# A change to a kernel

A Trainium2 kernel in raw Bass. Each change is traced through the code before it is run; then its result is given, and at the end why.

## The inputs

From the reference program:

~~~python
D_MODEL = 1024
BATCH = 1
SEQ = 256
DEPTH = 2
DEC_BATCH = 8
DEC_SEQ = 4
PAST_LEN = 2048
PAGE_SIZE = 128
CHUNK = 128
N_GROUPS_A = 8
D_A = 1024
GROUP_A = D_A // N_GROUPS_A
D_B = 1024
CONV_W = 3
D_PLE = 256
N_KEYS = 128
N_EXPERTS = N_KEYS * N_KEYS
PEER_HEADS = 8
D_QUERY = 256
D_HALF = D_QUERY // 2
TOPK = 16
PEER_BLOCK = 256
EPS = 1e-6
D_IN = 2 * D_A + 3 * D_B + 2 * D_MODEL
kernel_name = 'hybrid_gmlp_shortconv_peer_decoder_step'
_drawn_inputs = setup_inputs
def setup_inputs(seed: int = 0) -> dict:
    key = jax.random.key(seed)
    ks = jax.random.split(key, 32)
    f32 = jnp.float32
    nrm = lambda k, s, sc: (jax.random.normal(k, s, f32) * sc).astype(f32)
    gain = lambda k, s: 1.0 + 0.02 * jax.random.normal(k, s, f32)
    return {
        'x_prompt': nrm(ks[0], (BATCH, SEQ, D_MODEL), 1.0),
        'x_sample': nrm(ks[1], (DEC_BATCH, DEC_SEQ, D_MODEL), 1.0),
        'state_conv': nrm(ks[2], (DEPTH, DEC_BATCH, CONV_W - 1, D_B), 1.0),
        'p_prompt': nrm(ks[3], (DEPTH, BATCH, SEQ, D_PLE), 1.0),
        'p_sample': nrm(ks[4], (DEPTH, DEC_BATCH, DEC_SEQ, D_PLE), 1.0),
        'ln1': gain(ks[5], (DEPTH, D_MODEL)),
        'w_in': nrm(ks[6], (DEPTH, D_MODEL, D_IN), D_MODEL ** -0.5),
        'ln_v': gain(ks[7], (DEPTH, D_A)),
        'w_s': nrm(ks[8], (DEPTH, N_GROUPS_A, CHUNK, CHUNK), CHUNK ** -0.5),
        'b_s': gain(ks[9], (DEPTH, N_GROUPS_A, CHUNK)),
        'conv_w': nrm(ks[10], (DEPTH, CONV_W, D_B), CONV_W ** -0.5),
        'w_a': nrm(ks[11], (DEPTH, D_A, D_MODEL), D_A ** -0.5),
        'w_b': nrm(ks[12], (DEPTH, D_B, D_MODEL), D_B ** -0.5),
        'w_o': nrm(ks[13], (DEPTH, D_MODEL, D_MODEL), D_MODEL ** -0.5),
        'ln2': gain(ks[14], (DEPTH, D_MODEL)),
        'w_q': nrm(ks[15], (DEPTH, D_MODEL, PEER_HEADS * D_QUERY), D_MODEL ** -0.5),
        'k1': nrm(ks[16], (DEPTH, N_KEYS, D_HALF), D_HALF ** -0.5),
        'k2': nrm(ks[17], (DEPTH, N_KEYS, D_HALF), D_HALF ** -0.5),
        'u_tab': nrm(ks[18], (DEPTH, N_EXPERTS, D_MODEL), D_MODEL ** -0.5),
        'v_tab': nrm(ks[19], (DEPTH, N_EXPERTS, D_MODEL), PEER_HEADS ** -0.5),
        'ln3': gain(ks[20], (DEPTH, D_MODEL)),
        'w_pg': nrm(ks[21], (DEPTH, D_MODEL, D_MODEL), D_MODEL ** -0.5),
        'w_ple': nrm(ks[22], (DEPTH, D_PLE, D_MODEL), D_PLE ** -0.5),
        'ln_f': gain(ks[23], (D_MODEL,)),
    }
def setup_inputs(seed=0):
    import zlib
    import numpy as np
    out = dict(_drawn_inputs(seed))
    spreads = {}
    factors = {'ln3': 19.532, 'ln_f': 8.435}
    for name, (base, spread) in spreads.items():
        noise = np.random.default_rng([zlib.crc32(name.encode()), seed]).standard_normal(out[name].shape)
        drawn = base * np.exp(spread * noise) if base else spread * noise
        out[name] = __import__('jax').numpy.asarray(drawn.astype(out[name].dtype))
    for name, factor in factors.items():
        out[name] = (out[name] * factor).astype(out[name].dtype)
    return out
~~~

## The kernel

This version passes the check below. Parts that the changes do not touch are left out, as marked.

~~~python
import concourse.bass as bass
from concourse import mybir
from contextlib import ExitStack
P = 128
DEPTH = 2
D = 1024
C = D // P
SEQ, DEC_B, DEC_S = 256, 8, 4
DEC = DEC_B * DEC_S
T = SEQ + DEC
CHUNK = 128
GROUPS = 8
HEADS = 8
KEYS = 128
TOPK = 16
D_PLE = 256
CP = D_PLE // P
EPS = 1e-6
TILES = SEQ // P
PER_BLOCK = P // DEC
S_BLOCKS = HEADS // PER_BLOCK
BLOCKS = S_BLOCKS + TILES * HEADS
PAIRS = BLOCKS // 2
PICKS = S_BLOCKS * TOPK
RING = 3
N_EXPERTS = KEYS * KEYS
W_SCALE = 32768.0
W_TINY = 2.0 ** -24
EXT = 2 + SEQ + DEC_B * (2 + DEC_S)
SEGS = ["v", "u", "c", "x", "b", "ga", "gb"]
Q_A = 14
Q_B = 16
Q_O = 18
Q_Q = 20
Q_U = 24
Q_V = Q_U + KEYS // 4
Q_PLE = Q_V + KEYS // 4
Q_PG = Q_PLE + 1
QUADS = Q_PG + 2
UNITS = 4 * QUADS
U_MIX = 16
GROUP = 4
N_GROUPS = SEQ // GROUP
PER_QUAD = N_GROUPS // U_MIX
U_ONLY = 3
U_TOP = KEYS // 4 - U_ONLY - U_MIX
N_FINE = 4 * (U_TOP + U_ONLY)
LOWS = KEYS + 1
E_MIX = 4 * (U_TOP + U_ONLY)
EVACS = UNITS - KEYS - 2 * 4
NORMS = 4
SQUARES = 4 * C
V_BANK = [0, 1, 2, 3, 5, 6, 7, 4]
OUT_BANK = [4, 5, 6, 7, 2, 3, 4, 5]
PLE_BANK = [0, 0, 6, 2]
GATE_BANK = [0, 1, 2, 3, 5, 6, 7, 3]
PREPS = 8 * C + CP
T_OPS = 4 * C
HALF = KEYS // 8
X_UNITS = C * T // SEQ
X_UPS = 2 * C
# ... lines 62 to 65 left out
ALU = mybir.AluOpType
ACT = mybir.ActivationFunctionType
AX = mybir.AxisListType
LOWEST = -3.0e38
def hybrid_trunk(nc, stream, u_rows, x_in, pe_in, conv_in, gains_in, ws_in, ws_blk_in, bias_in, keys_in,
                 y_out, conv_out, v_out):
    ctx = ExitStack()
    with ctx:
        def sb(name, shape, dt, where=ctx):
            return where.enter_context(nc.sbuf_tensor(name, shape, dt))
        def sem(name):
            return ctx.enter_context(nc.semaphore(name))
# ... lines 78 to 81 left out
        h_lo = sb("h_lo", [P, C, T], F32R)
        gains = sb("gains", [P, DEPTH, 8, C], F32)
        iota = sb("iota", [P, P], F32)
        ident = sb("ident", [P, P], F32)
# ... lines 86 to 99 left out
        z = sb("z", [P, 7 * C, T], F32, front)
        t_op = sb("t_op", [P, C, T], F32, front)
        b_hi = sb("b_hi", [P, C, T], F32R, front)
        b_lo = sb("b_lo", [P, C, T], F32R, front)
        ext = sb("ext", [P, C, EXT], F32, front)
        root = sb("root", [P, T], F32, front)
        mixer = ExitStack()
        v_tok = sb("v_tok", [P, 3, D], F32, mixer)
# ... lines 108 to 111 left out
        after = sb("after", [P, C, 2 + 2 * DEC_B], F32, mixer)
# ... lines 113 to 149 left out
        ps = ctx.enter_context(nc.psum_tensor("ps", [P, 8, 512], F32))
# ... lines 151 to 153 left out
        def small(at, n):
            return ps[:, 6, at:at + n]
# ... lines 156 to 160 left out
        x_keep = nc.dram_tensor("x_keep", (P, C * T), F32, kind="Internal").ap()
# ... lines 162 to 176 left out
        mixw_ok = sem("mixw_ok")
        pe_got = sem("pe_got")
        keys_got = sem("keys_got")
        kept = sem("kept")
        back = sem("back")
        out_v = sem("out_v")
        out_c = sem("out_c")
        out_y = sem("out_y")
        sq_ok = sem("sq_ok")
        sum_ok = sem("sum_ok")
        ss_ok = sem("ss_ok")
        rt_ok = sem("rt_ok")
        t_ok = sem("t_ok")
        conv_ok = sem("conv_ok")
        op_hi = sem("op_hi")
        op_lo = sem("op_lo")
        plus = sem("plus")
        scaled = sem("scaled")
        sig = sem("sig")
        tr_ok = sem("tr_ok")
        tok_ok = sem("tok_ok")
        s_ok = sem("s_ok")
        s_used = sem("s_used")
        s_sum = sem("s_sum")
        part_hi = sem("part_hi")
        sq_dve = sem("sq_dve")
        sq_last = sem("sq_last")
        x_up = sem("x_up")
        cx_ok = sem("cx_ok")
        after_ok = sem("after_ok")
        tap_ok = [sem(f"tap_ok{k}") for k in range(3)]
        sc_ok = sem("sc_ok")
        sc_in = sem("sc_in")
        top_ok = sem("top_ok")
        ex_ok = sem("ex_ok")
        rt_w = sem("rt_w")
        rT_ok = sem("rT_ok")
        rT_in = sem("rT_in")
        hot_eq = sem("hot_eq")
        hot_up = sem("hot_up")
        hot_low = sem("hot_low")
        g_ok = sem("g_ok")
        g_used = sem("g_used")
        iota_ok = sem("iota_ok")
        au_ok = sem("au_ok")
        ones_ok = sem("ones_ok")
        m_hi = sem("m_hi")
        m_lo = sem("m_lo")
        fold_ok = sem("fold_ok")
        copies_ok = sem("copies_ok")
        xs_ok = sem("xs_ok")
        v_tile = sem("v_tile")
        v_half = sem("v_half")
        v_hi = sem("v_hi")
        v_lo = sem("v_lo")
# ... lines 232 to 236 left out
        ring_used = sem("ring_used")
        dots_ok = sem("dots_ok")
        gelu_s = sem("gelu_s")
        share_ok = sem("share_ok")
        block = ctx.enter_context(nc.Block())
        def flat(ap):
            return ap.rearrange("p a b -> p (a b)")
        def sample(ap):
            return ap.rearrange("p c (b s) -> p c b s", b=DEC_B)
        def unit_ap(tensor, k):
            return tensor[:, bass.ds(k, 1), :].rearrange("p o n -> p (o n)")
        @block.sync
        def _(sp):
            quads = stream.rearrange("(q j) p n -> j q p n", j=4)
            sp.dma_start(gains[:, :, :, :], gains_in).then_inc(gains_got, 16)
            sp.dma_start(raw[:, 0, :], quads[0, 0]).then_inc(raw_in[0], 16)
            for c in range(0, C, 2):
                sp.dma_start(x[:, c:c + 2, :], x_in[:, c:c + 2, :]).then_inc(x_got[c // 2], 16)
            for j in range(1, 4):
                sp.dma_start(raw[:, j, :], quads[j, 0]).then_inc(raw_in[j], 16)
            with sp.Fori(1, DEPTH * QUADS) as q:
                free = [sp.snap(q * 4 + (j - 3)) for j in range(4)]
                for j in range(4):
                    src = quads[j][bass.ds(q, 1)].rearrange("o p n -> (o p) n")
                    sp.wait_ge(lo, free[j])
                    sp.dma_start(raw[:, j, :], src).then_inc(raw_in[j], 16)
            for c in range(0, C, 2):
                sp.wait_ge(t_ok, DEPTH * T_OPS + c + 2)
                sp.dma_start(y_out[:, c:c + 2, :], t_op[:, c:c + 2, :]).then_inc(out_y, 16)
        @block.gpsimd
        def _(pool):
            v_rows = stream.rearrange("k p n -> (k p) n")
            pool.iota(iota[:, :], [[1, P]], base=0, channel_multiplier=0,
                      allow_small_or_imprecise_dtypes=True).then_inc(const_pool, 1)
            pool.wait_ge(const_dve, 3)
            pool.affine_select(ident[:, :], ident[:, :], [[-1, P]], ALU.is_equal, 0.0, base=0,
                               channel_multiplier=1).then_inc(const_pool, 1)
            def sum_chunks(n, direct=0):
                acc = sq[:, 0, :]
                for k in range(1, C - direct):
                    pool.wait_ge(sq_ok, n + k + 1)
                    a = pool.tensor_tensor(acc, acc, sq[:, k, :], ALU.add)
                    if k < C - direct - 1:
                        pool.drain()
                a.then_inc(sum_ok, 1)
            for L in range(DEPTH):
                sum_chunks(L * SQUARES)
                pool.wait_ge(x_up, L * X_UPS + C)
                pool.sem_inc(passed, 1)
                pool.memset(ws_blk[:, :, :], 0.0)
                pool.drain()
                pool.dma_start(ws[:, :, :], ws_in[bass.ds(L, 1)].rearrange("o p g t -> (o p) g t")
                               ).then_inc(mixw_got, 16)
                pool.dma_start(bias[:, :, :], bias_in[bass.ds(L, 1)].rearrange("o p g t -> (o p) g t")).then_inc(mixw_got, 16)
                pool.dma_start(prev[:, :, :, :].rearrange("p c b s -> p (c b s)"),
# ... lines 292 to 306 left out
                sum_chunks(L * SQUARES + C)
                pool.wait_ge(t_ok, L * T_OPS + 2 * C)
                pool.sem_inc(passed, 1)
                pool.dma_start(v_out[bass.ds(L, 1)].rearrange("o p c t -> (o p) c t"),
                               t_op[:, :, SEQ:T]).then_inc(out_v, 16)
                pool.wait_ge(conv_got, L * 32 + 32)
                pool.sem_inc(passed, 1)
# ... lines 314 to 327 left out
                pool.dma_start(conv_out[bass.ds(L, 1)].rearrange("o p c s -> (o p) (c s)"),
                               flat(after[:, :, :])).then_inc(out_c, 16)
                pool.wait_ge(t_ok, L * T_OPS + 3 * C)
                pool.sem_inc(passed, 1)
                pool.dma_start(keys[:, :, :], keys_in[bass.ds(L, 1)].rearrange("o p h k -> (o p) h k")
# ... lines 333 to 340 left out
                def lower(k, lo_col, hi_col):
                    return pool.tensor_tensor(w_lo[:, k % 2, lo_col:hi_col], raw[:, k, lo_col:hi_col],
                                              w_hi[:, k % 2, lo_col:hi_col].bitcast(F32), ALU.subtract)
# ... lines 344 to 349 left out
                def gather(k):
                    table, at = (u_rows, 0) if k < PICKS else (v_rows, 1)
                    if k >= RING:
                        pool.wait_ge(ring_used, L * (2 * PICKS) + (k - RING + 1))
                        pool.sem_inc(passed, 1)
                    pool.indirect_dma_start(ring[k % RING], None, table,
                                            bass.IndirectOffsetOnAxis(ap=rows[:, at, k % PICKS:k % PICKS + 1], axis=0)
                                            ).then_inc(ring_in[k % RING], 16)
                pool.wait_ge(rows_ok, L + 1)
                pool.sem_inc(passed, 1)
                for k in range(RING - 1):
                    gather(k)
                def lower_unit(q, j):
                    pool.wait_ge(hi, L * UNITS + q * 4 + (j + 3))
                    lower((j + 2) % 4, 0, D // 2).then_inc(lo_half, 1)
                    lower((j + 2) % 4, D // 2, D).then_inc(lo, 1)
                with pool.Fori(Q_V - U_MIX, Q_V - 1) as q:
                    for j in range(4):
                        lower_unit(q, j)
                for j in range(3):
                    lower_unit(Q_V - 1, j)
                pool.wait_ge(evac, L * EVACS + (4 + 4 * Q_V))
                pool.sem_inc(passed, 1)
                pool.dma_start(pe_op[:, :, :], pe_in[bass.ds(L, 1)].rearrange("o p c t -> (o p) c t")
                               ).then_inc(pe_got, 16)
                for k in range(RING - 1, 2 * PICKS):
                    gather(k)
                    if k == PICKS:
                        pool.wait_ge(m_lo, L * KEYS + X_UNITS)
                        pool.sem_inc(passed, 1)
                        pool.dma_start(flat(x[:, :, :]), x_keep).then_inc(back, 16)
                pool.drain()
                sum_chunks(L * SQUARES + 3 * C, direct=C // 2)
            pool.wait_ge(out_v, 16 * DEPTH)
            pool.wait_ge(out_c, 16 * DEPTH)
            pool.wait_ge(kept, 16 * DEPTH)
            pool.wait_ge(out_y, 16 * C // 2)
        @block.scalar
        def _(act):
            for _ in range(4):
                act.nop().then_inc(evac, 1)
            act.wait_ge(const_dve, 3)
            def squares(c):
                act.activation(sq[:, c, :], x[:, c, :], ACT.Square).then_inc(sq_ok, 1)
            act.activation(spare[:, :], eps[:, :], ACT.Copy)
            act.wait_ge(raw_in[0], 16)
            act.activation(w_hi[:, 0, :], raw[:, 0, :], ACT.Copy).then_inc(hi, 1)
            act.wait_ge(gains_got, 16)
            for c in range(C):
                act.wait_ge(x_got[c // 2], 16)
                act.activation(h_hi[:, c, :], x[:, c, :], ACT.Copy, scale=gains[:, 0, 0, c:c + 1]).then_inc(op_hi, 1)
            act.wait_ge(raw_in[1], 16)
            act.activation(w_hi[:, 1, :], raw[:, 1, :], ACT.Copy).then_inc(hi, 1)
            for c in range(C):
                squares(c)
            for L in range(DEPTH):
                q0 = L * QUADS
                u0 = L * UNITS
                def split(q, j):
                    act.wait_ge(raw_in[j], (q0 + q) * 16 + 16)
                    act.activation(w_hi[:, j % 2, :], raw[:, j, :], ACT.Copy).then_inc(hi, 1)
                def split_ple(j):
                    act.wait_ge(raw_in[j], (q0 + Q_PLE) * 16 + 16)
                    act.activation(w_hi[:, j % 2, 0:D // 2], raw[:, j, 0:D // 2], ACT.Copy).then_inc(hi, 1)
                def segment(q_first, quads, evacuate):
                    with act.Fori(0, quads) as i:
                        for j in range(4):
                            act.wait_ge(mm, u0 + i * 4 + (4 * q_first + j + 1))
                            evacuate(i, j).then_inc(evac, 1)
                            split(i + (q_first + (j + 2) // 4), (j + 2) % 4)
# ... lines 420 to 435 left out
                def fine_segment(first, quads, beside=None):
                    with act.Fori(first, first + quads) as i:
                        fine_quad(i, beside)
                def bring_table(func):
                    act.activation(spare[:, :], eps[:, :], func)
                def mean_root(n):
                    bring_table(ACT.Sqrt)
                    act.wait_ge(ss_ok, L * NORMS + n)
                    act.activation(root[:, :], ps[:, 4, 0:T], ACT.Sqrt, bias=eps[:, 0:1],
                                   scale=1.0 / D).then_inc(rt_ok, 1)
                def upper(dst, src, scale=1.0):
                    act.activation(dst, src, ACT.Copy, scale=scale).then_inc(op_hi, 1)
                def gain(kind, c):
                    return gains[:, :, :, :].rearrange("p l k c -> p (l k c)")[:, bass.ds(L * (8 * C) + kind * C + c, 1)]
                def emptied(n):
                    act.wait_ge(evac, L * EVACS + (n + 5))
                def to_z(first, func):
                    def evacuate(i, j):
                        return act.activation(unit_ap(z, i * 4 + (first + j)), ps[:, j, 0:T], func)
                    return evacuate
                def step(q, j):
                    act.wait_ge(mm, u0 + q * 4 + (j + 1))
                    split(q + (j + 2) // 4, (j + 2) % 4)
                def gelu(n):
                    emptied(n)
                    return act.activation(unit_ap(z, n), unit_ap(z, n), ACT.Gelu_apprx_tanh)
# ... lines 462 to 470 left out
                with act.Fori(0, 2) as i:
                    for j in range(4):
                        step(i + 2, j)
                        act.wait_ge(t_ok, L * T_OPS + i * 4 + (j + 1))
                        upper(unit_ap(b_hi, i * 4 + j), unit_ap(t_op, i * 4 + j))
                        gelu(i * 4 + (8 + j))
                        act.activation(unit_ap(sq, i * 4 + j), unit_ap(z, i * 4 + j), ACT.Square).then_inc(sq_ok, 1)
# ... lines 478 to 485 left out
                def to_rows(k):
                    act.wait_ge(tr_ok, L * 3 + (k + 1))
                    for half in range(2):
                        rows = P if k < 2 else DEC
                        a = act.activation(v_tok[0:rows, k, half * 512:half * 512 + 512],
                                           ps[0:rows, 4 + (2 * k + half) % 4, :], ACT.Copy)
                    a.then_inc(tok_ok, 1)
# ... lines 493 to 497 left out
                def mixed(c):
                    act.wait_ge(s_used, L * GROUPS + (c + 1))
                    upper(h_hi[:, c, :], z[:, 8 + c, :])
                def first_tap(c):
                    if c == C - 1:
                        act.wait_ge(op_lo, L * PREPS + (2 * C + 1))
                        act.sem_inc(passed, 1)
                    act.wait_ge(cx_ok, L * C + (c + 1))
                    act.activation(conv[:, c, 0:EXT - 2], ext[:, c, 0:EXT - 2], ACT.Copy, scale=taps[:, 0, c:c + 1]
                                   ).then_inc(tap_ok[0], 1)
# ... lines 508 to 529 left out
                with act.Fori(0, 2) as i:
                    for j in range(4):
                        step(i + Q_B, j)
                        act.wait_ge(t_ok, L * T_OPS + i * 4 + (2 * C + j + 1))
                        upper(unit_ap(h_hi, i * 4 + j), unit_ap(t_op, i * 4 + j))
                for c in range(C):
# ... lines 536 to 547 left out
                with act.Fori(0, 2) as i:
                    for j in range(4):
                        step(i + (Q_Q + 1), j)
                        act.wait_ge(t_ok, L * T_OPS + i * 4 + (3 * C + j + 1))
                        upper(unit_ap(h_hi, i * 4 + j), unit_ap(t_op, i * 4 + j))
                for b in range(PER_BLOCK):
# ... lines 554 to 569 left out
                def one_tiles(e, n):
                    return act.activation(mat[:, bass.ds(e, n), :].rearrange("p o t -> p (o t)"),
                                          ones[:, 0:1].to_broadcast([P, n * SEQ]), ACT.Copy)
# ... lines 573 to 581 left out
                def low_halves(g, b, of):
                    act.wait_ge(hot_up, L * N_GROUPS + g + 1)
                    for t in of:
                        act.activation(hots[b][:, 2, t, :], hots[b][:, 0, t, :], ACT.Copy,
                                       scale=routeT[:, 3, bass.ds(g * GROUP + t, 1)]).then_inc(hot_low, 1)
                def mixing_gelu(j):
                    act.activation(ps[:, j, 0:SEQ], ps[:, j, 0:SEQ], ACT.Gelu_apprx_tanh).then_inc(au_ok, 1)
                def mat_upper(e, j):
                    act.activation(h_hi[:, j, 0:SEQ], unit_ap(mat, e), ACT.Copy).then_inc(m_hi, 1)
                def rest_of_ones(u, j):
                    if j == 2:
                        act.wait_ge(rT_in, L + 1)
                        low_halves(0, 0, range(GROUP))
                    one_tiles((u - (E_MIX - 4)) * below + E_MIX, below)
# ... lines 596 to 618 left out
                def expert_quads(first, last):
                    with act.Fori(first, last) as i:
                        for j in range(4):
                            k = (j + 2) % 4
                            act.wait_ge(v_half, L * KEYS + i * 4 + (j + 1))
                            act.wait_ge(raw_in[k], (q0 + i) * 16 + (16 * (Q_V + (j + 2) // 4) + 16))
                            act.activation(w_hi[:, k % 2, 0:D // 2], raw[:, k, 0:D // 2], ACT.Copy).then_inc(v_hi, 1)
                            mat_upper(i * 4 + (j + 3), (j + 3) % 4)
                            act.wait_ge(mm, u0 + i * 4 + (4 * Q_V + j + 1))
                            act.activation(w_hi[:, k % 2, D // 2:D], raw[:, k, D // 2:D], ACT.Copy).then_inc(hi, 1)
# ... lines 629 to 635 left out
                def unit_done(q, j):
                    act.wait_ge(mm, u0 + (q * 4 + j + 1))
                def keep_sum(tile, half):
                    act.activation(v_sum[:, tile, half * 512:half * 512 + 512], ps[:, 4 + 2 * tile + half, :], ACT.Copy,
                                   scale=1.0 / W_SCALE).then_inc(sum_act, 1)
                for j in range(2):
                    act.wait_ge(v_half, L * KEYS + (KEYS - 3 + j))
# ... lines 643 to 657 left out
                def gained(c):
                    act.wait_ge(x_up, L * X_UPS + (C + c + 1))
                    upper(b_hi[:, c, :], x[:, c, :], gain(3, c))
                def keep_ple(j):
                    for k in range(2):
                        a = act.activation(z[:, 2 * j + k, :], ps[:, PLE_BANK[j] + k, 0:T], ACT.Copy)
                    a.then_inc(evac, 1)
                def gate_upper(j):
                    act.wait_ge(raw_in[j], (q0 + Q_PG) * 16 + 16)
                    act.activation(w_hi[:, j, D // 2:D], raw[:, j, D // 2:D], ACT.Copy).then_inc(part_hi, 1)
                def gate_rest(j):
                    unit_done(Q_PLE, j + 2)
                    act.activation(w_hi[:, j, 0:D // 2], raw[:, j, 0:D // 2], ACT.Copy).then_inc(hi, 1)
# ... lines 671 to 691 left out
                def sigmoid(c):
                    act.wait_ge(scaled, L * C + (c + 1))
                    act.activation(ps[:, GATE_BANK[c], 0:T], ps[:, GATE_BANK[c], 0:T], ACT.Sigmoid).then_inc(sig, 1)
                def next_operand(c):
                    act.wait_ge(x_up, L * X_UPS + (2 * C + c + 1))
                    if L < DEPTH - 1:
                        upper(h_hi[:, c, :], x[:, c, :], gain(7, c))
                    squares(c)
                step(Q_PG, 0)
                step(Q_PG, 1)
                mean_root(4)
                step(Q_PG, 2)
                sigmoid(0)
                sigmoid(1)
                next_operand(0)
                step(Q_PG, 3)
                sigmoid(2)
                next_operand(1)
                step(Q_PG + 1, 0)
                sigmoid(3)
                sigmoid(4)
                next_operand(2)
                for c in range(5, C):
                    if c == 5 or L < DEPTH - 1:
                        step(Q_PG + 1, c - 4)
                    sigmoid(c)
                    next_operand(c - 2)
                next_operand(C - 2)
                if L < DEPTH - 1:
                    next_operand(C - 1)
            act.activation(spare[:, :], eps[:, :], ACT.Sqrt)
            act.wait_ge(ss_ok, DEPTH * NORMS + 1)
            act.activation(root[:, :], ps[:, 4, 0:T], ACT.Sqrt, bias=eps[:, 0:1], scale=1.0 / D).then_inc(rt_ok, 1)
        @block.vector
        def _(dve):
            dve.memset(ones[:, :], 1.0).then_inc(const_dve, 1)
            dve.memset(ident[:, :], 1.0).then_inc(const_dve, 1)
            dve.memset(eps[:, :], EPS).then_inc(const_dve, 1)
            for _ in range(2):
                dve.nop().then_inc(g_used, 1)
            dve.wait_ge(gains_got, 16)
            dve.sem_inc(x_up, C)
            def first_lower(j):
                dve.wait_ge(hi, j + 1)
                dve.tensor_tensor(w_lo[:, j, :], raw[:, j, :], w_hi[:, j, :].bitcast(F32),
                                  ALU.subtract).then_inc(lo, 1)
            first_lower(0)
            for c in range(C):
                dve.wait_ge(op_hi, c + 1)
                dve.scalar_tensor_tensor(out=h_lo[:, c, :], in0=x[:, c, :], scalar=gains[:, 0, 0, c:c + 1],
                                         in1=h_hi[:, c, :].bitcast(F32), op0=ALU.mult, op1=ALU.subtract
                                         ).then_inc(op_lo, 1)
            first_lower(1)
            dve.wait_ge(const_pool, 2)
            dve.tensor_tensor(fold[:, :], ident[:, 0:DEC], ident[:, DEC:2 * DEC], ALU.add)
            dve.drain()
            for b in range(2, PER_BLOCK):
                dve.tensor_tensor(fold[:, :], fold[:, :], ident[:, b * DEC:b * DEC + DEC], ALU.add)
                dve.drain()
            dve.memset(row_base[:, 0:1], 0.0)
            dve.memset(row_base[:, 1:2], 4.0 * Q_V * P)
            dve.drain().then_inc(fold_ok, 1)
            for L in range(DEPTH):
                u0 = L * UNITS
                def split(q, j):
                    dve.wait_ge(hi, u0 + q * 4 + (j + 1))
                    dve.tensor_tensor(w_lo[:, j % 2, :], raw[:, j, :], w_hi[:, j % 2, :].bitcast(F32),
                                      ALU.subtract).then_inc(lo, 1)
                def ahead(q, j):
                    split(q + (j + 2) // 4, (j + 2) % 4)
                def segment(q_first, quads):
                    dve.sem_inc(passed, 1)
                    with dve.Fori(0, quads) as i:
                        for j in range(4):
                            ahead(i + q_first, j)
                def gain(kind, c):
                    return gains[:, :, :, :].rearrange("p l k c -> p (l k c)")[:, bass.ds(L * (8 * C) + kind * C + c, 1)]
                def evacuated(quads):
                    dve.wait_ge(evac, L * EVACS + (4 + 4 * quads))
                def inverse_root(n):
                    dve.wait_ge(rt_ok, L * NORMS + n)
                    dve.reciprocal(root[:, :], root[:, :])
                    dve.drain()
                def normalised(kind, c, src):
                    dve.scalar_tensor_tensor(out=unit_ap(t_op, c), in0=unit_ap(src, c), scalar=gain(kind, c),
                                             in1=root[:, :], op0=ALU.mult, op1=ALU.mult).then_inc(t_ok, 1)
                def lower(n, c, hi_of, lo_of, src):
                    dve.wait_ge(op_hi, L * PREPS + n + 1)
                    dve.tensor_tensor(unit_ap(lo_of, c), unit_ap(src, c), unit_ap(hi_of, c).bitcast(F32),
                                      ALU.subtract).then_inc(op_lo, 1)
                def lower_scaled(n, c, kind, hi_of, lo_of):
                    dve.wait_ge(op_hi, L * PREPS + n + 1)
                    dve.scalar_tensor_tensor(out=lo_of[:, c, :], in0=x[:, c, :], scalar=gain(kind, c),
                                             in1=hi_of[:, c, :].bitcast(F32), op0=ALU.mult, op1=ALU.subtract
                                             ).then_inc(op_lo, 1)
                def evacuate(q, j, dst, factor):
                    dve.wait_ge(mm, u0 + q * 4 + (j + 1))
                    dve.tensor_tensor(dst, ps[:, j, 0:T], factor, ALU.mult).then_inc(evac, 1)
                def first_v(n):
                    dve.wait_ge(mm, u0 + (n + 1))
                    dve.tensor_tensor(z[:, n, :], ps[:, V_BANK[n], 0:T], root[:, :], ALU.mult).then_inc(evac, 1)
                for n in range(3):
                    ahead(0, n)
# ... lines 795 to 805 left out
                for i in range(2):
                    for j in range(4):
                        evacuate(i + 2, j, unit_ap(z, i * 4 + (8 + j)), root[:, :])
                        normalised(0, i * 4 + j, x)
                        if i * 4 + j < C - 1:
                            ahead(i + 2, j)
                        lower(i * 4 + (C + j), i * 4 + j, b_hi, b_lo, t_op)
                ahead(3, 3)
                ahead(4, 0)
# ... lines 815 to 822 left out
                def biased(g):
                    dve.wait_ge(s_ok, L * GROUPS + (g + 1))
                    dve.tensor_tensor(ps[:, 4 + g % 4, 0:T], ps[:, 4 + g % 4, 0:T], bias[:, g, :],
                                      ALU.add).then_inc(s_sum, 1)
                def spatial(g):
                    dve.wait_ge(s_sum, L * GROUPS + (g + 1))
                    dve.tensor_tensor(z[:, 8 + g, :], ps[:, 4 + g % 4, 0:T], z[:, 8 + g, :],
                                      ALU.mult).then_inc(s_used, 1)
                def mixed_lower(c):
                    dve.wait_ge(op_hi, L * PREPS + (2 * C + c + 1))
                    dve.tensor_tensor(h_lo[:, c, :], z[:, 8 + c, :], h_hi[:, c, :].bitcast(F32),
                                      ALU.subtract).then_inc(op_lo, 1)
                def tap(k, c):
                    dve.wait_ge(tap_ok[k - 1], L * C + (c + 1))
                    dve.scalar_tensor_tensor(out=conv[:, c, 0:EXT - 2], in0=ext[:, c, k:EXT - 2 + k],
                                             scalar=taps[:, k, c:c + 1], in1=conv[:, c, 0:EXT - 2],
                                             op0=ALU.mult, op1=ALU.add).then_inc(tap_ok[k], 1)
                def conv_gate(c):
                    dve.wait_ge(tap_ok[2], L * C + (c + 1))
                    dve.tensor_tensor(z[:, 32 + c, 0:SEQ], z[:, 32 + c, 0:SEQ], conv[:, c, 0:SEQ], ALU.mult)
                    dve.tensor_tensor(sample(z[:, 32:40, SEQ:T])[:, c, :, :], sample(z[:, 32:40, SEQ:T])[:, c, :, :],
                                      sample(conv[:, :, 2 + SEQ:EXT])[:, c, :, 0:DEC_S], ALU.mult).then_inc(conv_ok, 1)
# ... lines 845 to 884 left out
                with dve.Fori(0, 2) as i:
                    for j in range(4):
                        evacuate(i + Q_B, j, unit_ap(t_op, i * 4 + j), unit_ap(z, i * 4 + (48 + j)))
                        dve.wait_ge(evac, L * EVACS + i * 4 + (4 * Q_B + j + 5))
                        dve.tensor_tensor(unit_ap(t_op, i * 4 + j), unit_ap(t_op, i * 4 + j),
                                          unit_ap(z, i * 4 + (40 + j)), ALU.add).then_inc(t_ok, 1)
                        ahead(i + Q_B, j)
                        lower(i * 4 + (4 * C + j), i * 4 + j, h_hi, h_lo, t_op)
# ... lines 893 to 1009 left out
                def matches(g, b):
                    grid = [P, 2, GROUP, P]
                    dve.tensor_tensor(hots[b][:, 0:2, :, :], iota_ps.unsqueeze(1).unsqueeze(1).to_broadcast(grid),
                                      routeT[:, 0:2, bass.ds(g * GROUP, GROUP)].unsqueeze(3).to_broadcast(grid),
                                      ALU.is_equal).then_inc(hot_eq, 1)
                def shared(g, b):
                    dve.wait_ge(hot_eq, L * N_GROUPS + g + 1)
                    dve.tensor_tensor(hots[b][:, 0, :, :], hots[b][:, 0, :, :],
                                      share_ps[:, bass.ds(g * GROUP, GROUP)].unsqueeze(2).to_broadcast([P, GROUP, P]),
                                      ALU.mult).then_inc(hot_up, 1)
# ... lines 1020 to 1048 left out
                def last_tile():
                    dve.wait_ge(au_ok, (L + 1) * (4 * U_MIX))
                    dve.wait_ge(g_used, (L + 1) * N_GROUPS + 2)
                    tile = mat[:, KEYS - 1, :]
                    dve.tensor_tensor(tile, tile, ps[:, 3, 0:SEQ], ALU.mult).then_inc(evac, 1)
                def mat_lower(e, j):
                    dve.wait_ge(m_hi, L * KEYS + e + 1)
                    dve.tensor_tensor(h_lo[:, j, 0:SEQ], unit_ap(mat, e), h_hi[:, j, 0:SEQ].bitcast(F32),
                                      ALU.subtract).then_inc(m_lo, 1)
# ... lines 1058 to 1068 left out
                def lower_half(u, half, ready, done):
                    k = (u + 2) % 4
                    at = half * (D // 2)
                    ready()
                    dve.tensor_tensor(w_lo[:, k % 2, at:at + D // 2], raw[:, k, at:at + D // 2],
                                      w_hi[:, k % 2, at:at + D // 2].bitcast(F32), ALU.subtract).then_inc(done, 1)
                def first_half(u):
                    lower_half(u, 0, lambda: dve.wait_ge(v_hi, L * (KEYS - 2) + (u + 1)), v_lo)
                def second_half(u):
                    lower_half(u, 1, lambda: dve.wait_ge(hi, u0 + (4 * Q_V + u + 3)), lo)
                def landed(k):
                    before = (2 * PICKS - k % RING + RING - 1) // RING
                    dve.wait_ge(ring_in[k % RING], L * (16 * before) + 16 * (k // RING + 1))
                def dot(k):
                    landed(k)
                    dve.tensor_tensor_reduce(out=ring[k % RING], in0=ring[k % RING], in1=xs[:, :], scale=1.0,
                                             scalar=0.0, op0=ALU.mult, op1=ALU.add, accum_out=act_s[:, k:k + 1]
                                             ).then_inc(ring_used, 1)
                def weighted(k):
                    landed(k)
                    w = act_s[:, k - PICKS:k - PICKS + 1]
                    if k == PICKS:
                        dve.tensor_scalar(acc[:, :], ring[k % RING], w, None, ALU.mult).then_inc(ring_used, 1)
                    else:
                        dve.wait_ge(ring_used, L * (2 * PICKS) + k)
                        dve.scalar_tensor_tensor(out=acc[:, :], in0=ring[k % RING], scalar=w, in1=acc[:, :],
                                                 op0=ALU.mult, op1=ALU.add).then_inc(ring_used, 1)
# ... lines 1096 to 1115 left out
                def ahead_ple(j):
                    dve.wait_ge(hi, u0 + (4 * Q_PLE + j + 1))
                    dve.tensor_tensor(w_lo[:, j % 2, 0:D // 2], raw[:, j, 0:D // 2],
                                      w_hi[:, j % 2, 0:D // 2].bitcast(F32), ALU.subtract).then_inc(lo, 1)
                def add_experts(c):
                    dve.wait_ge(turned, L * C + (c + 1))
                    dve.tensor_tensor(x[:, c, :], x[:, c, :], ps[:, OUT_BANK[c], 0:T], ALU.add).then_inc(x_up, 1)
                def ple_lower(c):
                    lower_scaled(7 * C + CP + c, c, 3, b_hi, b_lo)
# ... lines 1125 to 1147 left out
                def gate_lower(j):
                    dve.wait_ge(part_hi, L * 2 + (j + 1))
                    dve.tensor_tensor(w_lo[:, j, D // 2:D], raw[:, j, D // 2:D],
                                      w_hi[:, j, D // 2:D].bitcast(F32), ALU.subtract)
                    dve.wait_ge(hi, u0 + (4 * Q_PG + j + 1))
                    dve.tensor_tensor(w_lo[:, j, 0:D // 2], raw[:, j, 0:D // 2],
                                      w_hi[:, j, 0:D // 2].bitcast(F32), ALU.subtract).then_inc(lo, 1)
# ... lines 1155 to 1162 left out
                gate_lower(1)
                dve.wait_ge(x_up, L * X_UPS + 2 * C)
                for c in range(C // 2, C):
                    dve.tensor_tensor(sq[:, c, :], x[:, c, :], x[:, c, :], ALU.mult).then_inc(sq_dve, 1)
                def scale(c):
                    dve.wait_ge(mm, u0 + (Q_PG * 4 + c + 1))
                    dve.tensor_tensor(ps[:, GATE_BANK[c], 0:T], ps[:, GATE_BANK[c], 0:T], root[:, :], ALU.mult).then_inc(scaled, 1)
                def gate(c):
                    dve.wait_ge(sig, L * C + (c + 1))
                    dve.tensor_tensor(ps[:, GATE_BANK[c], 0:T], ps[:, GATE_BANK[c], 0:T], z[:, c, :], ALU.mult).then_inc(plus, 1)
                def add_gated(c):
                    dve.wait_ge(plus, L * C + (c + 1))
                    dve.tensor_tensor(x[:, c, :], x[:, c, :], ps[:, GATE_BANK[c], 0:T], ALU.add).then_inc(x_up, 1)
                def next_lower(c):
                    if L < DEPTH - 1:
                        lower_scaled(8 * C + CP + c, c, 7, h_hi, h_lo)
                ahead(Q_PG, 0)
                ahead(Q_PG, 1)
                inverse_root(4)
                scale(0)
                scale(1)
                ahead(Q_PG, 2)
                gate(0)
                add_gated(0)
                scale(2)
                gate(1)
                add_gated(1)
                next_lower(0)
                for c in (3, 4):
                    scale(c)
                    ahead(Q_PG + c // 4, c % 4)
                    gate(c - 1)
                    add_gated(c - 1)
                    next_lower(c - 2)
                for c in (5, 6):
                    scale(c)
                    gate(c - 1)
                    add_gated(c - 1)
                    if c == 5 or L < DEPTH - 1:
                        ahead(Q_PG + c // 4, c % 4)
                    next_lower(c - 2)
                scale(C - 1)
                gate(C - 2)
                add_gated(C - 2)
                if L < DEPTH - 1:
                    ahead(Q_PG + 1, 3)
                gate(C - 1)
                add_gated(C - 1)
                next_lower(C - 3)
                next_lower(C - 2)
                next_lower(C - 1)
            dve.wait_ge(x_up, DEPTH * X_UPS + C)
            dve.tensor_tensor(sq[:, C - 1, :], x[:, C - 1, :], x[:, C - 1, :], ALU.mult).then_inc(sq_last, 1)
            dve.wait_ge(rt_ok, DEPTH * NORMS + 1)
            dve.reciprocal(root[:, :], root[:, :])
            dve.drain()
            for c in range(C):
                dve.scalar_tensor_tensor(out=t_op[:, c, :], in0=x[:, c, :], scalar=gains[:, DEPTH - 1, 7, c:c + 1],
                                         in1=root[:, :], op0=ALU.mult, op1=ALU.mult).then_inc(t_ok, 1)
        @block.tensor
        def _(pe):
            pe.wait_ge(const_dve, 3)
            pe.wait_ge(const_pool, 2)
            def sum_squares(n, direct=0):
                pe.wait_ge(sum_ok, n)
                m = pe.matmul(ps[:, 4, 0:T], ones[:, :], sq[:, 0, :], start=True, stop=(direct == 0))
                if direct:
                    pe.wait_ge(sq_dve, direct * ((n + NORMS - 1) // NORMS))
                for c in range(C - direct, C):
                    m = pe.matmul(ps[:, 4, 0:T], ones[:, :], sq[:, c, :], start=False, stop=(c == C - 1))
                m.then_inc(ss_ok, 1)
            for L in range(DEPTH):
                u0 = L * UNITS
                e0 = L * EVACS
                def product(out, j, col, rhs_hi, rhs_lo, first, last):
                    wh = w_hi[:, j % 2, col:col + P]
                    wl = w_lo[:, j % 2, col:col + P]
                    pe.matmul(out, wh, rhs_hi, start=first, stop=False)
                    pe.matmul(out, wh, rhs_lo, start=False, stop=False)
                    return pe.matmul(out, wl, rhs_hi, start=False, stop=last)
                def unit(q, j, evac_q, a_hi, a_lo):
                    pe.wait_ge(lo, u0 + q * 4 + (j + 1))
                    pe.wait_ge(evac, e0 + evac_q * 4 + (j + 1))
                    for c in range(C):
                        m = product(ps[:, j, 0:T], j, c * P, a_hi[:, c, :], a_lo[:, c, :], c == 0, c == C - 1)
                    m.then_inc(mm, 1)
                def segment(q_first, quads, a_hi=h_hi, a_lo=h_lo, skipped=0):
                    pe.sem_inc(passed, 1)
                    with pe.Fori(0, quads) as i:
                        for j in range(4):
                            unit(i + q_first, j, i + (q_first - skipped), a_hi, a_lo)
                def operand(n):
                    pe.wait_ge(op_lo, L * PREPS + n)
                def first_quad(q, n, skipped=0, a_hi=h_hi, a_lo=h_lo, squares=None,
                               order=range(C), until=(0, 0, 0, 0), squares_at=1, direct=0, after=0):
                    for j in range(after, 4):
# ... lines 1259 to 1261 left out
                        if q == 0:
                            pe.wait_ge(x_up, L * X_UPS + (j + 1 if j < 3 else C))
                        else:
                            pe.wait_ge(evac, e0 + ((q - skipped) * 4 + j + 1))
                        for k, c in enumerate(order):
# ... lines 1267 to 1272 left out
                def unit_pair():
                    for j, chunks in ((0, range(5)), (1, range(3)), (0, range(5, C)), (1, range(3, C))):
                        pe.wait_ge(lo, u0 + (j + 1))
                        pe.wait_ge(x_up, L * X_UPS + (j + 1))
                        for c in chunks:
                            if j == 0:
                                operand(c + 1)
                            m = product(ps[:, j, 0:T], j, c * P, h_hi[:, c, :], h_lo[:, c, :], c == 0, c == C - 1)
                        if chunks[-1] == C - 1:
                            m.then_inc(mm, 1)
                if L:
                    unit_pair()
                first_quad(0, 0, squares=1, squares_at=2, after=2 if L else 0)
                for j in range(4):
                    pe.wait_ge(lo, u0 + (4 + j + 1))
# ... lines 1288 to 1295 left out
                segment(5, 1, b_hi, b_lo)
                pe.wait_ge(t_ok, L * T_OPS + 2 * C)
                def turn_rows(k):
                    n = P if k < 2 else DEC
                    if k == 2:
                        pe.wait_ge(tok_ok, L * 3 + 1)
                    for c in range(C):
                        m = pe.transpose(ps[0:n, 4 + (2 * k + c // 4) % 4, c % 4 * P:c % 4 * P + P],
                                         t_op[:, c, k * P:k * P + n], ident[:, :])
                    m.then_inc(tr_ok, 1)
                turn_rows(0)
# ... lines 1307 to 1312 left out
                def spatial(g):
                    if g >= 4:
                        pe.wait_ge(s_used, L * GROUPS + (g - 3))
                    out = ps[:, 4 + g % 4, 0:T]
                    for k in range(2):
                        pe.matmul(out[:, k * P:k * P + P], v_tok[:, k, g * P:g * P + P], ws[:, g, :],
                                  start=True, stop=True)
                    pe.matmul(out[:, SEQ:T], v_tok[0:DEC, 2, g * P:g * P + P], ws_blk[:, g, :],
                              start=True, stop=True).then_inc(s_ok, 1)
# ... lines 1322 to 1436 left out
                def ple_unit(j):
                    pe.wait_ge(lo, u0 + (4 * Q_PLE + j + 1))
                    for k in range(2):
                        for c in range(CP):
                            m = product(ps[:, PLE_BANK[j] + k, 0:T], j, (k * CP + c) * P,
                                        h_hi[:, 4 + c, :], h_lo[:, 4 + c, :], c == 0, c == CP - 1)
                    m.then_inc(mm, 1)
                def ple_kept(j):
                    pe.wait_ge(evac, e0 + (4 * (Q_PLE - KEYS // 4) + j + 5))
                def turn(c):
                    out = ps[:, OUT_BANK[c], :]
                    for tile in range(TILES):
                        pe.transpose(out[:, tile * P:tile * P + P], v_sum[:, tile, c * P:c * P + P], ident[:, :])
                    pe.matmul(out[:, SEQ:T], acc[:, c * P:c * P + P], fold[:, :], start=True, stop=True
                              ).then_inc(turned, 1)
# ... lines 1452 to 1461 left out
                for c in (6, 7):
                    pe.wait_ge(x_up, L * X_UPS + (C + c - 5))
                    turn(c)
                pe.wait_ge(x_up, L * X_UPS + (C + 4))
                ple_unit(2)
                pe.wait_ge(x_up, L * X_UPS + (C + 6))
                ple_unit(3)
                first_quad(Q_PG, 7 * C + CP, skipped=KEYS // 4, a_hi=b_hi, a_lo=b_lo, squares=4, until=(2, 0, 4, 0), direct=C // 2)
                for j in range(4):
                    pe.wait_ge(lo, u0 + (4 * (Q_PG + 1) + j + 1))
                    if j == 0:
                        pe.wait_ge(x_up, L * X_UPS + 2 * C)
                    if j == 3:
                        pe.wait_ge(x_up, L * X_UPS + (2 * C + 4))
                    for c in range(C):
                        m = product(ps[:, GATE_BANK[4 + j], 0:T], j, c * P, b_hi[:, c, :], b_lo[:, c, :], c == 0, c == C - 1)
# ... lines 1478 to 1485 left out
def kernel(x_prompt, x_sample, state_conv, p_prompt, p_sample, ln1, w_in, ln_v, w_s, b_s, conv_w, w_a, w_b,
# ... lines 1487 to 1490 left out
    def lay(a):
        return np.ascontiguousarray(np.asarray(a))
    def tiles(w):
        w = np.asarray(w)
        k, n = w.shape
        return w.reshape(k // P, P, n // P, P).transpose(2, 1, 0, 3).reshape(n // P, P, k)
# ... lines 1497 to 1516 left out
    def tokens(prompt, sample):
        f = prompt.shape[-1]
        a = np.concatenate([np.asarray(prompt).reshape(SEQ, f), np.asarray(sample).reshape(DEC, f)])
        return lay(a.T.reshape(f // P, P, T).transpose(1, 0, 2))
    def per_feature(a):
        return np.asarray(a).reshape(C, P).T
    gains = np.empty((P, DEPTH, 8, C), np.float32)
# ... lines 1524 to 1545 left out
    ins = [nc.dram_tensor(n, a.shape, F32, kind="ExternalInput").ap() for n, a in arrays.items()]
    shapes = {"y_out": (P, C, T), "conv_out": (DEPTH, P, C, 2 + 2 * DEC_B),
              "v_out": (DEPTH, P, C, DEC)}
    outs = [nc.dram_tensor(n, sh, F32, kind="ExternalOutput").ap() for n, sh in shapes.items()]
# ... lines 1550 to 1552 left out
    after = got["conv_out"]
# ... lines 1554 to 1558 left out
~~~

## The check

Each version is built for the chip and then run in the instruction-level simulator with its race detector on. The run must end, and the outputs must be finite and agree with the reference within bounds. A version can fail by a data race, a semaphore race, a deadlock, NaN or inf, wrong values, a read of memory that it has not written, or a refusal by the build. The simulator fills memory that was never written with NaN and refuses most reads of bytes that still belong to an earlier tile.

## Change 1, to the kernel above

~~~diff
--- before.py
+++ after.py
@@ -201,6 +201,10 @@
         part_hi = sem("part_hi")
         sq_dve = sem("sq_dve")
         sq_last = sem("sq_last")
+        inv_ok = sem("inv_ok")
+        scaled_x = sem("scaled_x")
+        inv_copy = sem("inv_copy")
+        t_pool = sem("t_pool")
         x_up = sem("x_up")
         cx_ok = sem("cx_ok")
         after_ok = sem("after_ok")
@@ -261,7 +265,10 @@
                     sp.wait_ge(lo, free[j])
                     sp.dma_start(raw[:, j, :], src).then_inc(raw_in[j], 16)
             for c in range(0, C, 2):
-                sp.wait_ge(t_ok, DEPTH * T_OPS + c + 2)
+                if c < C - 2:
+                    sp.wait_ge(t_ok, DEPTH * T_OPS + c + 2)
+                else:
+                    sp.wait_ge(t_pool, 2)
                 sp.dma_start(y_out[:, c:c + 2, :], t_op[:, c:c + 2, :]).then_inc(out_y, 16)
         @block.gpsimd
         def _(pool):
@@ -380,6 +387,10 @@
                         pool.dma_start(flat(x[:, :, :]), x_keep).then_inc(back, 16)
                 pool.drain()
                 sum_chunks(L * SQUARES + 3 * C, direct=C // 2)
+            pool.wait_ge(scaled_x, 2)
+            pool.wait_ge(inv_copy, 1)
+            for c in range(C - 2, C):
+                pool.tensor_tensor(t_op[:, c, :], t_op[:, c, :], root[:, :], ALU.mult).then_inc(t_pool, 1)
             pool.wait_ge(out_v, 16 * DEPTH)
             pool.wait_ge(out_c, 16 * DEPTH)
             pool.wait_ge(kept, 16 * DEPTH)
@@ -722,6 +733,12 @@
             act.activation(spare[:, :], eps[:, :], ACT.Sqrt)
             act.wait_ge(ss_ok, DEPTH * NORMS + 1)
             act.activation(root[:, :], ps[:, 4, 0:T], ACT.Sqrt, bias=eps[:, 0:1], scale=1.0 / D).then_inc(rt_ok, 1)
+            act.wait_ge(x_up, DEPTH * X_UPS + C)
+            for c in range(C - 2, C):
+                act.activation(t_op[:, c, :], x[:, c, :], ACT.Copy, scale=gains[:, DEPTH - 1, 7, c:c + 1]
+                               ).then_inc(scaled_x, 1)
+            act.wait_ge(inv_ok, 1)
+            act.activation(root[:, :], ps[:, 5, 0:T], ACT.Copy).then_inc(inv_copy, 1)
         @block.vector
         def _(dve):
             dve.memset(ones[:, :], 1.0).then_inc(const_dve, 1)
@@ -1214,11 +1231,11 @@
             dve.wait_ge(x_up, DEPTH * X_UPS + C)
             dve.tensor_tensor(sq[:, C - 1, :], x[:, C - 1, :], x[:, C - 1, :], ALU.mult).then_inc(sq_last, 1)
             dve.wait_ge(rt_ok, DEPTH * NORMS + 1)
-            dve.reciprocal(root[:, :], root[:, :])
+            dve.reciprocal(ps[:, 5, 0:T], root[:, :]).then_inc(inv_ok, 1)
             dve.drain()
-            for c in range(C):
+            for c in range(C - 2):
                 dve.scalar_tensor_tensor(out=t_op[:, c, :], in0=x[:, c, :], scalar=gains[:, DEPTH - 1, 7, c:c + 1],
-                                         in1=root[:, :], op0=ALU.mult, op1=ALU.mult).then_inc(t_ok, 1)
+                                         in1=ps[:, 5, 0:T], op0=ALU.mult, op1=ALU.mult).then_inc(t_ok, 1)
         @block.tensor
         def _(pe):
             pe.wait_ge(const_dve, 3)
~~~

### Trace

1. The diff, hunk by hunk.
 - Semaphores: `inv_ok`, `scaled_x`, `inv_copy` and `t_pool` are added.
 - Sync tail: chunks 0, 2 and 4 still wait on `t_ok`. The DMA of chunks 6 and 7 waits on `t_pool` at 2.
 - Pool tail: two in-place multiplies of `t_op[:, 6:8, :]` by `root`, incrementing `t_pool`.
 - Scalar tail: after the last Sqrt, two scaled copies `x` to `t_op[:, 6:8, :]`, then a copy of `ps[:, 5, 0:T]` into `root`.
 - Vector tail: the reciprocal writes `ps[:, 5, 0:T]` instead of `root`. The final loop covers six chunks and reads bank 5.

2. Semaphore totals come first. `x_up` starts with `dve.sem_inc(x_up, C)`, which gives 8. Each layer adds `X_UPS` = 2 * 8 = 16, from `add_experts` and `add_gated`. The end value is 8 + 32 = 40, and the new wait `DEPTH * X_UPS + C` is 40. It is met by the last `add_gated(7)` of layer 1, so the scalar engine reads finished `x` chunks 6 and 7.

3. `t_ok`: `T_OPS` is 32, so the two layers give 64. The shorter loop gives 65 to 70. The sync waits are 66 at c = 0, 68 at c = 2 and 70 at c = 4. The c = 6 trip no longer needs 72; it needs `t_pool` at 2, which two Pool instructions supply. No wait is left above what its semaphore can reach.

4. Is there a cycle? Scalar Sqrt raises `rt_ok`, then the scalar engine waits for `x_up` at 40, which the vector engine reached before waiting on `rt_ok`. The vector engine raises `inv_ok` on the reciprocal, the scalar copy raises `inv_copy`, Pool raises `t_pool`, and sync issues the last DMA. Pool reaches its `out_y` wait at 16 * 8 // 2 = 64 only after its multiplies, and sync issues four DMAs for 64. The chain is acyclic, provided the unseen tensor tail raises `ss_ok` to 9 as before.

5. Does the early scalar write of `t_op[:, 6]` overtake an old reader? In layer 1 the vector engine reads `t_op` in `lower(...)`, and its `x_up` increments come later on the same in-order engine. The scalar engine's own `upper(...)` reads raise `op_hi`, for which the vector engine's `lower(...)` waits before those `x_up` increments. The tensor transposes are covered by `act.wait_ge(tr_ok, ...)`. The Pool DMA `v_out` reads all eight chunks at columns 256 to 287. The Q_B loop then overwrites these bytes in the same layer, so any wait on `out_v` would belong before it, in lines left out at 845 to 884. That order existed before the change and precedes `x_up` = 40. The new write adds no earlier point than that loop.

6. Could another buffer share the bytes of `t_op` at that time? The allocations after `mixer` are left out. The write is placed after the last Sqrt on the scalar engine, hence after `ss_ok` = 9, and after all `x_up`. The old vector write stood behind the same `ss_ok` through `rt_ok`. The start of the write moved by no more than the reciprocal and its drain, so no new overlap is visible.

7. `root` has these accesses in order: scalar Sqrt write, vector read `dve.reciprocal(ps[:, 5, 0:T], root[:, :])`, scalar write after `act.wait_ge(inv_ok, 1)`, Pool read after `pool.wait_ge(inv_copy, 1)`. The increment of `inv_ok` sits on the reciprocal itself, so it fires at completion. The six vector operations no longer read `root`; their `in1` is bank 5. No race on `root` remains.

8. Operand legality: the reciprocal writes fp32 to PSUM. Each `scalar_tensor_tensor` has one PSUM tensor input, within the limit of one. Pool touches only `t_op` and `root`, both SBUF, which respects its lack of PSUM access. The scalar copy with a [P, 1] scale is a form the kernel already uses. Region 0:T is 288 * 4 = 1152 bytes, inside the 2 KiB bank.

9. Earlier users of bank 5: `GATE_BANK[4]` is 5. Tensor unit 4 finished before `scale(4)`, the scalar `sigmoid(4)` before `gate(4)`, and `add_gated(4)` read it before the tail. The printed final `sum_squares` target is bank 4. Lines 1478 to 1485 of the tensor tail are left out and are not guessed at. The write into bank 5 is ordered after every printed user.

10. Who reads bank 5 after the reciprocal? The vector engine passes `dve.drain()` and issues c = 0 to 5, each with `in1=ps[:, 5, 0:T]`. The scalar engine, released by `inv_ok` = 1, issues `act.activation(root[:, :], ps[:, 5, 0:T], ACT.Copy)`. Does anything keep these apart? The vector engine waits on no semaphore after `rt_ok`, and `inv_copy` is waited on by Pool only. Nothing makes the scalar copy wait for `t_ok` 70. Both start from the same event, the end of the reciprocal.

11. Size of the overlap: the scalar copy streams 288 elements, about 240 ns plus its fixed part. The six vector operations stream 288 elements each at 0.96 GHz, about 300 ns apiece and about 1.8 us in all. The scalar engine has already issued its two scaled copies while the tail waited, or issues them for well under 1.8 us. The scalar read then falls within the six vector reads, on all four quadrants of bank 5.

12. Does read against read matter? As bytes it is harmless, since neither side writes. The Trainium skill's page on PSUM (Partial Sum Buffer) says otherwise for banks: two different engines on one bank and quadrant at once raise `PSUM_COLLISION`, a scalar read with a vector read included, and colliding readers mostly get wrong data. Its rule is to guard by bank and quadrant with semaphores. No line here does so. Whether the simulator's detector counts two reads as a conflict is not shown by the printed code.

13. Values: chunks 6 and 7 become (x * gain) * (1/root), which is the same product with fp32 rounding. Pool reads `t_op` after `scaled_x` = 2. The last DMA reads after `t_pool` = 2. The arithmetic is right.

14. Weighing: counts, liveness, operand legality and the reuse of `root` all hold. The one fault is the unordered pair of reads of bank 5 by the scalar and vector engines, met right after the reciprocal on practically every schedule. It is a bank conflict rather than a byte race, so a detector that compares only writes would let it through. The forecast is a PSUM bank conflict at that pair, with real doubt left for a pass.

Verdict before the run: it fails with a data race (chance of passing: 46 in 100).

### Result

The version failed with a data race.

~~~text
PsumBankConflict: PSUM bank conflict (core 0): DVE READ(ps) and the earlier Activation READ(ps) both use PSUM bank 5, partitions 0-31, and nothing orders them: the earlier instruction is Activation instruction #2677 and engine DVE is only synchronized with Activation instructions through #2674.
Prior Instruction I-4651 : ACT Activation wait:S[inv_ok]>=1 out=[dt.float32@root_set:[[288, 128], [1, 288]]] in=[dt.float32@ps_set+2560:[[4096, 128], [1, 288]], 0, 1, 0] func=ActivationFunctionType.Copy  update:S[inv_copy]++1
Current Instruction I-10116 : DVE TensorScalarPtr out=[dt.float32@t_op_set:[[2304, 128], [1, 288]]] in=[dt.float32@x_set:[[2304, 128], [1, 288]], dt.float32@gains_set+120:[[128, 128], [1, 1]], dt.float32@ps_set+2560:[[4096, 128], [1, 288]]] op0=AluOpType.mult reverse0=False op1=AluOpType.mult reverse1=False apply_transpose=False is_tensor_scalar_addr=False is_scalar_tensor_tensor=True is_tensor_tensor_scan=False negate_second_output=False  update:S[t_ok]++1
~~~

## Trying a fix

Step 10 found this pair: Activation #2677, instruction I-4651, is the copy that raises `inv_copy`, and DVE I-10116 is one of the loop's bank 5 reads. DVE knows Activation only through #2674, so it has to wait on `inv_copy` before that loop.

~~~diff
--- before.py
+++ after.py
@@ -1233,4 +1233,5 @@
             dve.wait_ge(rt_ok, DEPTH * NORMS + 1)
             dve.reciprocal(ps[:, 5, 0:T], root[:, :]).then_inc(inv_ok, 1)
+            dve.wait_ge(inv_copy, 1)
             dve.drain()
             for c in range(C - 2):
~~~

The wait puts all six vector reads after the scalar read has completed, while Pool can still multiply beside the vector loop. `inv_copy` reaches 1 once; the copy needs only `inv_ok`, already raised by the reciprocal, so no cycle arises. The reciprocal itself drew no complaint against earlier bank 5 users. What remains is a second fault in the Pool or sync tail, or in left-out lines; the printed waits cover those accesses, so a pass is likely. Chance of passing: 90 in 100.

The patched version passed the check.

The run confirms that `dve.wait_ge(inv_copy, 1)` orders the scalar read of bank 5 before the six products; the patched version was not run on a chip. The patch cures the fault, giving up only the overlap of scalar copy and products. "has to wait" is too strong: the copy could instead wait for `t_ok` at 70. The forecast's "the printed waits cover those accesses" is, for left-out lines, a guess.

## Why change 1 failed

The Trainium skill's PSUM page gives the deciding rule, and the message agrees: two engines' accesses to one bank and quadrant need an order, reads included. Before the change the reciprocal stayed in `root`, in SBUF, where no bank rule applies, and the printed vector tail did not touch bank 5.

A chip would be harmed if the reads overlap, which the timings make likely: the skill reports `PSUM_COLLISION`, status 1004 and mostly wrong data for colliding readers. Not run.

The trace in hindsight. Step 10 decided it, with step 12 supplying the rule that two reads are enough. Step 6 contains a false sentence: "moved by no more than the reciprocal and its drain". The old write of chunk 6 also stood behind the products of chunks 0 to 5, so it moved by six products more. Steps 5, 6 and 9 lean on left-out lines for `out_v`, the allocations and the tensor tail. The result settles step 12's doubt: the checker does count two reads. The patched version keeps the early scalar writes of chunks 6 and 7, which supports the conclusions of steps 5 and 6 in the simulator. Neither the trace nor the runs showed a second fault.

To carry over. When a shared value is moved from SBUF into a PSUM bank, list every access to that bank, whichever bytes it touches, and check that semaphores order each pair from different engines on one quadrant of it, two reads included. An increment on the producer that releases a second reader does not order it against the first.
